# A change to a kernel

A Trainium2 kernel in Tile. Each change is traced through the code before it is run; then its result is given, and at the end why.

## The inputs

From the reference program:

~~~python
D_MODEL = 1024
BATCH = 1
SEQ = 512
DEPTH = 2
GRID_W = 64
CTX_LEN = 256
N_EVEN = (DEPTH + 1) // 2
N_ODD = DEPTH // 2
EPS = 1e-6
FOURIER_GROUPS = 4
FOURIER_GROUP_DIM = 128
FOURIER_WIDTH = FOURIER_GROUPS * FOURIER_GROUP_DIM
CONV_GROUPS = 4
CONV_WIDTH = 512
CONV_K = 3
EVEN_IN = FOURIER_WIDTH + 3 * CONV_WIDTH
EVEN_OUT = FOURIER_WIDTH + CONV_WIDTH
N_HEADS = 16
N_KV_HEADS = 4
GQA_GROUP = N_HEADS // N_KV_HEADS
HEAD_DIM = 64
Q_DIM = N_HEADS * HEAD_DIM
KV_DIM = N_KV_HEADS * HEAD_DIM
QKV_OUT = Q_DIM + 2 * KV_DIM
WINDOW = 128
ATT_BLOCK = 128
ROPE_BASE = 10000.0
ROPE_PAIRS_PER_AXIS = HEAD_DIM // 4
NEG_INF = -1e30
N_GROUPS = 4
EXPERTS_PER_GROUP = 8
N_EXPERTS = N_GROUPS * EXPERTS_PER_GROUP
TOP_K = 2
D_FF_EXPERT = 512
MOE_BLOCK = 128
kernel_name = "hybrid_fourier_conv_swa_hmoe_dit"
_drawn_inputs = setup_inputs
def setup_inputs(seed: int = 0) -> dict:
    key = jax.random.key(seed)
    ks = jax.random.split(key, 24)
    D = D_MODEL
    def nrm(k, shape, s):
        return jax.random.normal(k, shape, jnp.float32) * s
    return {
        "x": nrm(ks[0], (BATCH, SEQ, D), 1.0),
        "c": nrm(ks[1], (BATCH, D), 1.0),
        "ctx": nrm(ks[2], (BATCH, CTX_LEN, D), 1.0),
        "c_ctx": nrm(ks[3], (D,), 1.0),
        "w_mod": nrm(ks[4], (DEPTH, D, 6 * D), 0.5 * D ** -0.5),
        "b_mod": nrm(ks[5], (DEPTH, 6 * D), 0.01),
        "norm_mix_g": 1.0 + nrm(ks[6], (DEPTH, D), 0.02),
        "norm_ffn_g": 1.0 + nrm(ks[7], (DEPTH, D), 0.02),
        "w_in_even": nrm(ks[8], (N_EVEN, D, EVEN_IN), D ** -0.5),
        "conv_w": nrm(ks[9], (N_EVEN, CONV_K, CONV_WIDTH), CONV_K ** -0.5),
        "w_out_even": nrm(ks[10], (N_EVEN, EVEN_OUT, D), EVEN_OUT ** -0.5),
        "w_qkv": nrm(ks[11], (N_ODD, D, QKV_OUT), D ** -0.5),
        "q_norm_g": 1.0 + nrm(ks[12], (N_ODD, HEAD_DIM), 0.02),
        "k_norm_g": 1.0 + nrm(ks[13], (N_ODD, HEAD_DIM), 0.02),
        "sink_logit": nrm(ks[14], (N_ODD, N_HEADS), 1.0),
        "w_o": nrm(ks[15], (N_ODD, Q_DIM, D), Q_DIM ** -0.5),
        "w_router_g": nrm(ks[16], (DEPTH, D, N_GROUPS), D ** -0.5),
        "b_router_g": nrm(ks[17], (DEPTH, N_GROUPS), 0.01),
        "w_router_e": nrm(ks[18], (DEPTH, D, N_EXPERTS), D ** -0.5),
        "b_router_e": nrm(ks[19], (DEPTH, N_EXPERTS), 0.01),
        "w1": nrm(ks[20], (DEPTH, N_EXPERTS, D, D_FF_EXPERT), D ** -0.5),
        "w3": nrm(ks[21], (DEPTH, N_EXPERTS, D, D_FF_EXPERT), D ** -0.5),
        "w2": nrm(ks[22], (DEPTH, N_EXPERTS, D_FF_EXPERT, D), D_FF_EXPERT ** -0.5),
    }
def setup_inputs(seed=0):
    import zlib
    import numpy as np
    out = dict(_drawn_inputs(seed))
    spreads = {}
    factors = {'ctx': 2.875,
     'b_mod': 2.83,
     'norm_mix_g': 3.422,
     'norm_ffn_g': 3.579,
     'q_norm_g': 23.656,
     'k_norm_g': 22.098,
     'sink_logit': 8.0,
     'b_router_g': 31.098,
     'b_router_e': 7.757}
    for name, (base, spread) in spreads.items():
        noise = np.random.default_rng([zlib.crc32(name.encode()), seed]).standard_normal(out[name].shape)
        drawn = base * np.exp(spread * noise) if base else spread * noise
        out[name] = __import__('jax').numpy.asarray(drawn.astype(out[name].dtype))
    for name, factor in factors.items():
        out[name] = (out[name] * factor).astype(out[name].dtype)
    return out
~~~

## The kernel

This version passes the check below. Parts that the changes do not touch are left out, as marked.

~~~python
import math
from contextlib import contextmanager
import numpy as np
import concourse.bass as bass
import concourse.tile as tile
from concourse import mybir
from concourse.bass import ds
F32 = mybir.dt.float32
F32R = mybir.dt.float32r
BF = mybir.dt.bfloat16
I32 = mybir.dt.int32
AF = mybir.ActivationFunctionType
ALU = mybir.AluOpType
AX = mybir.AxisListType
PSUM = bass.MemoryType.PSUM
DRAM = bass.MemoryType.DRAM
D = 1024
L = 512
LC = 256
NE = 32
# ... lines 21 to 24 left out
TWICE = 5
# ... lines 26 to 70 left out
def body(tc, I, out, upto=None, dbg=None):
    nc = tc.nc
    V, S, G, T, Y = nc.vector, nc.scalar, nc.gpsimd, nc.tensor, nc.sync
    def pool(name, bufs=1, side="left", space=None):
# ... lines 75 to 101 left out
    small = pool("small", 2)
# ... lines 103 to 119 left out
    epst = stat.tile([128, 1], F32, name="epst")
    V.memset(epst, EPS)
    rsq = stat.tile([128, 2, 4], F32, name="rsq")
    def slot(i, shape, dt=F32):
        return R0.tile(shape, dt, name=f"w{i}")
    def rstd_steps(ss, n, div, bias=None, out=None):
        v = small.tile([128, n], F32, name=f"rv{n}")
        V.tensor_scalar(v, ss, 1.0 / div, EPS if bias is None else bias, op0=ALU.mult, op1=ALU.add)
        s = small.tile([128, n], F32, name=f"rs{n}")
        S.activation(s, ss, AF.Sqrt, bias=epst if bias is None else bias, scale=1.0 / div)
        yield
        r = small.tile([128, n], F32, name=f"rr{n}")
        V.reciprocal(r, s)
        t = small.tile([128, n], F32, name=f"rt{n}")
        V.scalar_tensor_tensor(t, r, -0.5, r, op0=ALU.mult, op1=ALU.mult)
        V.tensor_mul(t, t, v)
        r2 = small.tile([128, n], F32, name=f"rq{n}") if out is None else out
        V.scalar_tensor_tensor(r2, t, 1.5, r, op0=ALU.add, op1=ALU.mult)
        yield r2
    def rstd_of(ss, n, div):
        return list(rstd_steps(ss, n, div))[-1]
    def rows_and_logits(m, xm, hq, a2, b2, ws, crow, route, h2dst, wk, psum):
        xv = xm.rearrange("t (p k) -> t k p", k=8)
        parts, last = isinstance(h2dst, list), m == route.NT - 1
        h2 = hq.tile([128, D], F32, name="h2", bufs=2 if parts else 3)
# ... lines 145 to 154 left out
        for hf in range(2):
# ... lines 156 to 169 left out
        if parts:
            hi, lo = h2dst[m]
# ... lines 172 to 189 left out
        def f(shape, dt=F32):
# ... lines 191 to 206 left out
    class Route:
# ... lines 208 to 249 left out
        def tiles(self, m0, m1):
# ... lines 251 to 261 left out
            def first():
                V.scalar_tensor_tensor(k.rearrange("p m g e -> p (m g) e"), d.rearrange("p m g e -> p (m g) e"), 0.0,
                                       K("ew")[:, None, :].to_broadcast([128, n * 4, 8]), op0=ALU.is_equal, op1=ALU.mult)
# ... lines 265 to 322 left out
        def rest(self, psum):
# ... lines 324 to 339 left out
            def experts():
                X = t([32, 32])
                xc = t([32, 1])
                V.scalar_tensor_tensor(X, place[0:32], K("pcol", 32), i32[0:32], op0=ALU.is_equal, op1=ALU.mult)
                V.tensor_reduce(xc, X, axis=AX.X, op=ALU.add)
# ... lines 345 to 362 left out
            if quads:
# ... lines 364 to 368 left out
                V.tensor_reduce(place, cmp, axis=AX.X, op=ALU.add)
# ... lines 370 to 379 left out
            V.tensor_reduce(nb, gt, axis=AX.X, op=ALU.add)
# ... lines 381 to 409 left out
            V.tensor_reduce(gs, eg, axis=AX.X, op=ALU.add)
# ... lines 411 to 414 left out
            V.tensor_reduce(dd, dm, axis=AX.X, op=ALU.add)
# ... lines 416 to 440 left out
            V.tensor_reduce(tot, lim, axis=AX.X, op=ALU.add)
# ... lines 442 to 444 left out
            for i in range(0, 32, 8):
                V.tensor_tensor(cmp_, ci[0:1, None, :].to_broadcast([1, 8, 32]),
                                K("iota", 1)[:, i:i + 8, None].to_broadcast([1, 8, 32]), op=ALU.is_le)
                V.tensor_reduce(ef[:, i:i + 8], cmp_, axis=AX.X, op=ALU.add)
# ... lines 449 to 485 left out
    def overflow(layer, NT, tb, wt, w7, w8, mps, near):
        n_it = tc_value(tb["tot"][0:1, 0:1], 0, 12)
        with tc.If(n_it > 0):
# ... lines 489 to 493 left out
            xo = w7[:, 0:D]
            V.memset(xo, 0.0)
            with tc.For_i(0, n_it, 1) as it:
# ... lines 497 to 509 left out
                xt = w7[:, D:2 * D].rearrange("p (k t) -> p k t", k=8)
                if near["h2"]:
                    for hf in range(2):
                        p = mps.tile([128, 4, 128], F32, name="tp", bufs=2)
                        for q4 in range(4):
                            for i in range(4 * NT):
                                T.matmul(p[:, q4, :], near["h2"][i % NT][i // (2 * NT)].rearrange("t (p k) -> t k p", k=8)[:, hf * 4 + q4, :].bitcast(F32), oh[:, i % (2 * NT), :],
# ... lines 517 to 520 left out
                else:
                    p = mps.tile([128, 2], F32, name="tp", bufs=2)
# ... lines 523 to 532 left out
                    G.indirect_dma_start(out=xo, out_offset=None, in_=h2_d, in_offset=bass.IndirectOffsetOnAxis(ap=gi[:, 0:1], axis=0),
                                         bounds_check=NT * 128 - 1, oob_is_err=False)
                    xv = xo.rearrange("t (p k) -> t k p", k=8)
                    for hf in range(2):
                        p = mps.tile([128, 4, 128], F32, name="tp", bufs=2)
# ... lines 538 to 540 left out
                ps = [mps.tile([128, 512], F32, name=f"p{i}") for i in range(2)]
# ... lines 542 to 546 left out
                h = w7[:, 3 * D:3 * D + 512]
# ... lines 548 to 550 left out
                p = mps.tile([128, 4, 128], F32, name="tp", bufs=2)
                for k in range(4):
                    T.transpose(p[:, k, :], hv[:, k, :], ident)
                ht = w7[:, 3 * D + 512:].rearrange("p (k t) -> p k t", k=4)
                V.tensor_copy(ht, p)
                yo = w7[:, 2 * D:3 * D]
                pz = [mps.tile([128, 512], F32, name=f"yp{i}") for i in range(2)]
# ... lines 558 to 565 left out
                for m in range(NT):
# ... lines 567 to 569 left out
                    p = mps.tile([128, 128], F32, name="tp", bufs=2)
                    T.transpose(p, oh[:, m], ident)
                    V.tensor_copy(oh[:, m], p)
                    for hf in range(2):
                        hs = slice(hf * 512, hf * 512 + 512)
                        p = mps.tile([128, 512], F32, name="cp", bufs=2)
# ... lines 576 to 578 left out
            if not near["late"]:
                for m in range(NT):
                    for hf in range(2):
                        near["done"](m, hf, None)
    def tc_value(ap, lo, hi):
        return nc.values_load(ap, min_val=lo, max_val=hi, skip_runtime_bounds_check_because="bounded by the shapes")
    def moe(layer, NT, tb, ring, mp, mps, near):
        nslot = len(ring)
        W = {}
        issued = []
# ... lines 589 to 594 left out
        last = order[-1]
        steps = [(j, NE // 2) if near["spill"] and j == TWICE else (j,) for j in order]
# ... lines 597 to 599 left out
        after = dict(zip(order, order[1:]))
# ... lines 601 to 605 left out
        late = nslot - 1
        at = list(range(late)) + [0, 1, 2, 3, late]
        for i in range(len(at), 3 * NE):
            at.append(at[i - nslot])
# ... lines 610 to 615 left out
        def load(n):
            while queue:
# ... lines 618 to 627 left out
                todo = []
                for ab in pair:
                    name, t = names[j][ab], ring[at[i + ab % 2]]
                    if wn == "w2" and j == last:
                        w = src[wn][layer, name].rearrange("o (p k) f -> (o p) k f", p=128)
                        v = t.rearrange("p (k f) -> p k f", k=4)
                        for h, a, b in ((0, 0, 4), (1, 0, 2), (1, 2, 4)) if NT == 4 else ((0, 0, 4), (1, 0, 4)):
                            hs = slice(h * 512, h * 512 + 512)
                            todo.append((h * 4 + a, v[:, a:b, hs], w[:, a:b, hs]))
                    else:
                        w = src[wn][layer, name].rearrange("o (p k) f -> (o p) (k f)", p=128)
                        for a, b in ((0, 4), (4, 6), (6, 8)) if wn == "w3" and j == last and NT == 4 else ((0, 4), (4, 8)):
                            todo.append((a, t[:, a * 512:b * 512], w[:, a * 512:b * 512]))
                    W[j, wn, ab] = t.rearrange("p (k f) -> p k f", k=8 if wn != "w2" else 4)
                if near["spill"] or i != late - 1:
                    todo.sort(key=lambda x: x[0])
                for _, t, w in todo:
                    issued.append(Y.dma_start(t, w).ins)
                    if j == last or 12 < len(issued) <= 24:
                        tc.add_manual_dep(issued[-1], issued[-2].name,
                                          mybir.DependencyInfo(mybir.DependencyClass.NoSync, mybir.DependencyReason.DATA), reason="order")
                    if len(issued) in near["held"]:
                        tc.add_manual_dep(issued[-1], near["held"][len(issued)].ins.name,
                                          mybir.DependencyInfo(mybir.DependencyClass.Sync, mybir.DependencyReason.DATA), reason="pace")
# ... lines 652 to 658 stand in the diff
                                 bounds_check=NT * 128 - 1, oob_is_err=False)
        def one_hot(j):
            OT[j] = mp.tile([128, NT * 128], F32R, name="ot", bufs=3 if near["h2"] else 2)
            for h in range(NT // 2):
                near["mark"] = V.tensor_scalar(OT[j][:, h * 256:h * 256 + 256], near["iota"], near["tok"][h][:, j:j + 1], None, op0=ALU.is_equal)
        def tokens_slots(j):
            p = mps.tile([128, 4, 128], F32, name="tp", bufs=2)
            for m in range(4):
                T.transpose(p[:, m, :], OT[j][:, m * 128:(m + 1) * 128].bitcast(F32), ident)
            oh = mp.tile([128, 4, 128], F32R, name="oh")
            S.copy(oh, p)
            return oh
        def take(oh, hf):
            if near["h2"]:
                if not hf:
                    near["xr"] = mp.tile([128, D], F32, name="xr")
                p = mps.tile([128, 512], F32, name="tp", bufs=2)
                ks = [(m, i) for m in range(2) for i in range(2)] + [(m, i) for i in range(2) for m in (2, 3)]
                for n, (m, i) in enumerate(ks):
                    T.matmul(p, oh[:, m, :], near["h2"][m][i][:, hf * 512:hf * 512 + 512], start=n == 0, stop=n == 7)
                S.copy(near["xr"][:, hf * 512:hf * 512 + 512], p)
            return near["xr" if near["h2"] else "xg"].rearrange("t (p k) -> t k p", k=8)
        def turn(j, xr, hf):
            p = mps.tile([128, 4, 128], F32, name="tp", bufs=2)
            for q in range(4):
                T.transpose(p[:, q, :], xr[:, hf * 4 + q, :], ident)
            if near["h2"]:
                for q in range(4):
                    modulate(X[j][:, hf * 4 + q, :], p[:, q, :], hf * 4 + q)
            else:
                S.copy(X[j][:, hf * 4:hf * 4 + 4, :], p)
        def modulate(out, p, k):
            return S.activation(out, p, AF.Identity, bias=near["md"][:, 0, k:k + 1], scale=near["md"][:, 1, k:k + 1])
        def rows(j, hf, py_, between=lambda: None):
            ys = py_[hf]
            hs = slice(hf * 512, hf * 512 + 512)
            if j == last and NT > 4:
                V.tensor_mul(ys, ys, near["xg"][:, hs])
            elif NT > 4:
                yc = mp.tile([128, 512], F32, name="sg", bufs=2)
                V.scalar_tensor_tensor(yc, ys, near["gsc"][:, j:j + 1], near["grow"][1][:, hs], op0=ALU.mult, op1=ALU.mult)
                V.scalar_tensor_tensor(ys, ys, tb["gs"][:, j:j + 1], near["grow"][0][:, hs], op0=ALU.mult, op1=ALU.mult)
                V.tensor_add(ys, ys, yc)
            elif j == last and hf:
                Yr[j, hf] = [mp.tile([128, 512], F32, name="sg", bufs=2)]
                V.scalar_tensor_tensor(Yr[j, hf][0], ys, tb["gs"][:, j:j + 1], near["grow"][0][:, hs], op0=ALU.mult, op1=ALU.mult)
                return between()
            else:
                V.scalar_tensor_tensor(ys, ys, tb["gs"][:, j:j + 1], near["grow"][0][:, hs], op0=ALU.mult, op1=ALU.mult)
            Yr[j, hf] = [mp.tile([128, 512], F32R, name=f"y{hf}{i}", bufs=2 if both else 1) for i in range(2)]
            hi = S.copy(Yr[j, hf][0], ys)
            between()
            V.tensor_sub(Yr[j, hf][1], ys, Yr[j, hf][0].bitcast(F32))
            return hi
        def add(js, hf, m):
            xs = near["x1"][m][:, hf * 512:hf * 512 + 512]
            p = mps.tile([128, 512], F32, name="cp", bufs=2)
            js = js if isinstance(js, tuple) else (js,)
            for n, j in enumerate(js):
                for i, y in enumerate(Yr[j, hf]):
                    ot = OT[j][:, m * 128:(m + 1) * 128]
                    T.matmul(p, ot if len(Yr[j, hf]) > 1 else ot.bitcast(F32), y, start=n == 0 and i == 0, stop=n == len(js) - 1 and y is Yr[j, hf][-1])
            return V.tensor_add(xs, xs, p)
# ... lines 722 to 725 left out
        def due(all_):
            n = [len(x) for x in left]
            todo = []
            for hf in range(2):
                if n[hf] and (all_ or not both or n[hf] == 2 or hf and n[0] == 1):
                    todo += [(tuple(left[hf]), hf, m) for m in range(NT)]
                    left[hf].clear()
            return todo
        def beyond():
            free = [ring[i] for i in at[3 * NE - nslot:3 * NE - 2]]
            overflow(layer, NT, tb, free[:4], *free[4:], mps, near)
            chain.clear()
        def step(n):
            js = steps[n]
            j, end = js[0], n + 1 == len(steps)
            nj = None if end else steps[n + 1][0]
# ... lines 742 to 748 stand in the diff
            with in_order(PE, chain=chain):
                for i, wn in enumerate(("w1", "w3")):
                    for b in js:
                        if b != j and i == 0:
                            X[b] = mp.tile([128, 8, 128], F32, name="xt", bufs=2 if both else 1)
                            for hf in range(2):
                                turn(b, take(None, hf), hf)
                            gather(after[b])
                        ps = mps.tile([128, 512], F32, name=f"{'p' if b == j else 'yp'}{i}")
                        for q in range(8):
                            for ab in range(ne):
                                rs = slice(ab * sl, ab * sl + sl)
                                T.matmul(ps[rs], X[b][:, q, rs], W[j, wn, ab][:, q, :], start=q == 0, stop=q == 7)
                        if i == 0:
                            H[b] = mp.tile([128, 512], F32, name="sg", bufs=2)
                            si = S.activation(H[b], ps, AF.Silu)
                        else:
                            P1[b] = ps
                    used[0] += ne
                    fill()
                    if end and not near["late"] and i == 0:
                        adds(4)
            if near["h2"] and not end:
                one_hot(nj)
            for b in js:
                V.tensor_mul(H[b], H[b], P1[b])
            if end:
# ... lines 776 to 782 stand in the diff
                    V.scalar_tensor_tensor(f, near["grow"][1], near["gsc"][:, j:j + 1], f, op0=ALU.mult, op1=ALU.add)
            with in_order(PE, chain=chain):
                def middle(b):
                    hv = H[b].rearrange("t (p k) -> t k p", k=4)
                    p = mps.tile([128, 4, 128], F32, name="tp", bufs=2)
                    for q in range(4):
# ... lines 789 to 801 stand in the diff
                        oh = tokens_slots(nj)
                        adds(2)
                        take(oh, 0)
                        adds(2)
                        middle(j)
                        xr = take(oh, 1)
                        adds(2)
                        X[nj] = X_
                        turn(nj, xr, 0)
                        adds(2)
                        turn(nj, xr, 1)
                    else:
                        X[nj] = X_
# ... lines 815 to 819 left out
                        for b in js:
                            middle(b)
                        adds(len(todo))
                for b in js:
                    py_ = [mps.tile([128, 512], F32, name=f"{'yp' if b == j else 'p'}{i}") for i in range(2)]
                    for q in range(8):
                        hf = q // 4
                        for ab in range(ne):
                            rs = slice(ab * sl, ab * sl + sl)
                            T.matmul(py_[hf][rs, :], HT[b][:, q % 4, rs], W[j, "w2", ab][:, q % 4, hf * 512:hf * 512 + 512],
                                     start=q % 4 == 0, stop=q % 4 == 3)
                        if end and not near["late"]:
                            if q == 3:
                                rows(j, 0, py_)
                            if q > 5:
                                near["done"](q - 6, 0, add(j, 0, q - 6))
                    if not end:
                        for hf in range(2):
                            rows(b, hf, py_)
# ... lines 839 to 845 stand in the diff
            return py_
        def run(rest):
            X[0] = mp.tile([128, 8, 128], F32, name="xt", bufs=2 if both else 1)
            if not near["h2"]:
                near["held"].update({i: gather(0) for i in (13,)})
            one_hot(0)
            if near["h2"]:
                for f in near["lower"]:
                    lo = f()
                    tc.add_manual_dep(lo.ins, near["mark"].ins.name,
                                      mybir.DependencyInfo(mybir.DependencyClass.NoSync, mybir.DependencyReason.DATA), reason="order")
                    near["mark"] = lo
            with in_order(mybir.EngineType.PE, chain=near["chain"]):
                if near["h2"]:
                    oh = tokens_slots(0)
                    idle(4, lambda shape: mps.tile(shape, F32, name="cp", bufs=2))
                else:
                    oh = None
                for hf in range(2):
                    xr = take(oh, hf)
                for hf in range(2):
                    turn(0, xr, hf)
            if not near["h2"]:
                gather(order[1])
            with tc.issue_after(near["mark"].ins):
                rest()
            fill()
            for n in range(len(steps)):
# ... lines 874 to 881 stand in the diff
                        near["done"](m, 1, add(last, 1, m))
            if not near["late"]:
                beyond()
        return fill, run
    fdp = pool("fdp")
    sil = fdp.tile([128, 8, 32], F32, name="sil")
    G.memset(sil, 0.0)
    craw = fdp.tile([128, 2, 8], F32, name="craw")
    S.dma_start(craw[:, 0, :], I["c"].rearrange("b (p k) -> (b p) k", k=8))
    S.dma_start(craw[:, 1, :], I["c_ctx"].rearrange("(p k) -> p k", k=8))
    S.activation(sil[:, :, 0:2].rearrange("p k s -> p s k"), craw, AF.Silu)
    bm = fdp.tile([128, 512], F32, name="bm")
    G.memset(bm, 0.0)
    class ModFeed:
        def __init__(self, groups, psum_tile, whole=True):
            self.whole = whole
            self.todo = [(l, g, q) for l, g in groups for q in range(4)]
# ... lines 899 to 901 left out
        def load(self, i):
            if self.ld < len(self.todo):
                l, g, q = self.todo[self.ld]
                w = slot(i, [128, 2, 2048])
                src = I["w_mod"][l].rearrange("(p k) n -> p k n", k=8)[:, 2 * q:2 * q + 2, g * 2048:(g + 1) * 2048]
                for h in ((0, 1), (1, 2)) if self.whole and self.ld == 3 else ((0, 2),):
                    r = (Y if self.ld < 4 or not self.whole else G).dma_start(w[:, h[0]:h[1]], src[:, h[0]:h[1]])
                self.wt[self.ld] = (w, i)
                self.ld += 1
                return r.ins
        def step(self, again=-1):
            if self.cp >= len(self.todo):
                return
            l, g, q = self.todo[self.cp]
            w, i = self.wt.pop(self.cp)
            self.cp += 1
            if q == 0:
                bsrc = I["b_mod"][l, g * 2048:(g + 1) * 2048].rearrange("(q n) -> q n", q=4)
                for s in range(2):
                    G.dma_start(bm[s:128:32, :], bsrc)
            first, last = (q == 0, q == 3) if self.whole else (True, True)
            if first:
                self.ps = self.psum_tile()
            for kk in range(2):
                k = 2 * q + kk
                for cb in range(4):
                    T.matmul(self.ps[cb * 32:cb * 32 + 32, :], sil[:, k, :], w[:, kk, cb * 512:cb * 512 + 512],
                             start=first and kk == 0, stop=last and kk == 1)
            if again is not None:
                self.load(i if again < 0 else again)
            if last:
                self.sum = V.tensor_add(bm, self.ps, bm)
            if q == 3:
                for s in range(2):
                    G.dma_start(mod_d[l, s, g * 2048:(g + 1) * 2048].rearrange("(q n) -> q n", q=4), bm[s:128:32, :])
    class SumFeed:
        def __init__(self, layer, vectors, room):
            self.layer, self.rooms, self.at = layer, [room], 0
            self.acc = room.tile([128, D], F32, name="acc")
            self.todo = [(v, k) for v in vectors for k in range(8)]
            self.w = []
            self.ld = 0
            self.more()
        def more(self, *rooms):
# ... lines 946 to 948 left out
        def tile(self):
            self.at += 1
            return self.rooms[self.at % len(self.rooms)].tile([128, D], F32, name="mw", bufs=2)
        def load(self):
            if self.ld < len(self.todo):
                v, k = self.todo[self.ld]
                self.ld += 1
                self.w.append(self.tile())
                G.dma_start(self.w[-1], I["w_mod"][self.layer].rearrange("(p k) n -> p k n", k=8)[:, k, v * D:(v + 1) * D])
        def step(self):
            v, k = self.todo.pop(0)
# ... lines 960 to 968 left out
        def steps(self, n):
            for _ in range(min(n, len(self.todo))):
                self.step()
        def finish(self, v):
            ps, b = psB([128, 512]), self.tile()
            rows = b[0:64:32, 0:512]
            G.dma_start(rows, I["b_mod"][self.layer, v * D:(v + 1) * D].rearrange("(q n) -> q n", q=2))
# ... lines 976 to 979 left out
            G.dma_start(mod_d[self.layer, 0, v * D:(v + 1) * D].rearrange("(q n) -> q n", q=2), rows)
    xsrc = [I["x"][0, m * 128:(m + 1) * 128, :] for m in range(4)] + [I["ctx"][0, m * 128:(m + 1) * 128, :] for m in range(2)]
    pp = pool("ps0", space=PSUM)
    def psA(shape):
        return pp.tile(shape, F32, name="A", bufs=2)
    def psB(shape):
        return pp.tile(shape, F32, name="B", bufs=3)
# ... lines 987 to 994 left out
    def load_x():
        if len(xts) < 6:
            xts.append(st.tile([128, D], F32, name="xt", bufs=4))
            queue.append(Y.dma_start(xts[-1], xsrc[len(xts) - 1]).ins)
# ... lines 999 to 1002 left out
    for i in range(2):
        queue.append(feed.load(i))
# ... lines 1005 to 1010 left out
    for m in range(6):
        xt = xts[m]
        ss = small.tile([128, 1], F32, name="ss")
        S.activation(psA([128, D]), xt, AF.Square, accum_out=ss)
        r = rstd_of(ss, 1, D)
# ... lines 1016 to 1018 left out
        for hf in range(2):
# ... lines 1020 to 1022 left out
            if hf:
                S.copy(dst[:, hf * 4:hf * 4 + 4, c0:c0 + 128], p)
# ... lines 1025 to 1028 left out
        if m == 1:
            load_x()
            load_x()
            for i in range(2, 4):
                queue.append(feed.load(i))
# ... lines 1034 to 1037 left out
    wraw = slot(0, [128, 8, 512])
    for c0, c1 in ((0, 128), (128, 512)):
        Y.dma_start(wraw[:, :, c0:c1], wv[:, :, c0:c1])
    feed.load(2)
    feed.load(3)
    def gains():
        V.tensor_scalar(A1, AB[:, :, 1, :], 1.0, None, op0=ALU.add)
        V.tensor_mul(A1, A1, gmix[:, None, :].to_broadcast([128, 2, 8]))
# ... lines 1046 to 1051 left out
    gains()
# ... lines 1053 to 1056 left out
    def split_pre(g):
        w = wraw[:, :, g * 128:(g + 1) * 128]
        S.copy(wpre[:, g, 0], w)
        (V if g else G).tensor_sub(wpre[:, g, 1], w, wpre[:, g, 0].bitcast(F32))
    for s, xn in ((0, xnl), (1, xnc)):
        if s == 0:
            split_pre(0)
        for k in range(8):
            E = G if s or k > 4 else V
            if s == 0 and k > 4:
                V.tensor_scalar(hhi[s][:, k, :], xn[:, k, :], A1[:, s, k:k + 1], AB[:, s, 0, k:k + 1], op0=ALU.mult, op1=ALU.add)
            else:
                mm["hi", s, k] = S.activation(hhi[s][:, k, :], xn[:, k, :], AF.Identity, bias=AB[:, s, 0, k:k + 1], scale=A1[:, s, k:k + 1])
            E.tensor_scalar(xn[:, k, :], xn[:, k, :], A1[:, s, k:k + 1], AB[:, s, 0, k:k + 1], op0=ALU.mult, op1=ALU.add)
            E.tensor_sub(hlo[s][:, k, :], xn[:, k, :], hhi[s][:, k, :].bitcast(F32))
    close(st)
    ym = [R1a.tile([128, 2, 8, 256], F32R, name=f"r{i}") for i in range(2)]
    def put_y(g, pieces):
        if len(ym) == 2:
            ym.append(R1a.tile([128, 2, 8, 256], F32R, name="r2"))
        for i, v in enumerate(pieces):
            S.copy(ym[i][:, 0, g, :], v)
            V.tensor_sub(ym[i][:, 1, g, :], v, ym[i][:, 0, g, :].bitcast(F32))
    sp = pool("sp", side="right")
    tp = pool("ptmp")
    cw = tp.tile([128, 3, 4], F32, name="cw")
# ... lines 1083 to 1098 left out
    def proj_pre():
        ps = [psA([128, L + LC]) for _ in range(2)]
        for s in range(2):
            for g in range(2):
                if s == 0 and g == 1:
                    with tc.issue_after(mm["hi", 0, 4].ins):
                        split_pre(1)
                out = ps[g][:, s * L:L + s * LC]
                for i, (w, h) in enumerate(((0, hhi), (1, hhi), (0, hlo))):
                    for k in range(8):
                        mm["last"] = T.matmul(out, wpre[:, g, w, k, :], h[s][:, k, :], start=k == 0 and i == 0, stop=k == 7 and i == 2)
            if s == 0:
                with tc.issue_after(mm["last"].ins):
                    feed.step()
        return ps
    def proj(wr):
        ps = psA([128, L + LC])
        for kh in range(2):
            w = wr(kh * 4)
            whi = tp.tile([128, 4, 128], F32R, name="whi", bufs=3)
            S.copy(whi, w)
            wlo = tp.tile([128, 4, 128], F32R, name="wlo", bufs=3)
            V.tensor_sub(wlo, w, whi.bitcast(F32))
            for q in range(4):
                k = kh * 4 + q
                for i, (wt, ht) in enumerate(((whi, hhi), (whi, hlo), (wlo, hhi))):
                    T.matmul(ps[:, 0:L], wt[:, q, :], ht[0][:, k, :], start=k == 0 and i == 0, stop=k == 7 and i == 2)
                    mm["last"] = T.matmul(ps[:, L:], wt[:, q, :], ht[1][:, k, :], start=k == 0 and i == 0, stop=k == 7 and i == 2)
        return ps
    def four_a(g):
        ps = pre[g] if g < 2 else proj(lambda k0: wraw[:, k0:k0 + 4, g * 128:(g + 1) * 128])
        aT = tp.tile([128, L + LC + 4], F32, name="t3", bufs=2)
        S.copy(aT[:, 0:L + LC], ps)
        return aT
    def four_b(g, aT):
        U = fp.tile([128, 6, 256], F32, name="U")
        for mm in range(3):
# ... lines 1136 to 1139 left out
            S.copy(U[:, 2 * mm:2 * mm + 2, :], p)
# ... lines 1141 to 1167 left out
    for g in range(4):
        aT = four_a(g)
        if g:
            with tc.issue_after(mm["last"].ins):
                feed.step()
        if g == 0:
            with tc.issue_after(mm["last"].ins):
# ... lines 1175 to 1178 left out
        sums.steps(g)
# ... lines 1180 to 1185 left out
    def router_loads(layer, t, E, places):
# ... lines 1187 to 1194 left out
        for s_, place in enumerate(places):
            md.append(place.rearrange("p (a k) -> p a k", a=2))
            E.dma_start(md[s_], mod_d[layer, s_, 3 * D:5 * D].rearrange("(a p k) -> p a k", a=2, k=8))
# ... lines 1198 to 1200 left out
    for j in range(4):
        wr4 = wconv[j]
        pc = proj(lambda k0: wr4[:, k0:k0 + 4, 1, :])
        if prev is not None:
# ... lines 1205 to 1208 left out
            sums.more(cp)
# ... lines 1210 to 1212 left out
        csb = tp.tile([128, L + LC + 4], F32, name="t3", bufs=2)
        S.copy(csb[:, 0:L + LC], pc)
        feed.step()
        sums.steps(3)
        load_conv(j + 1)
        if j == 2:
            wout = load_wout(0, 3)
            whl0 = [slot(2, [128, 8, 512], F32R)]
            for k in range(8):
                S.copy(whl0[0][:, k, :], wout[:, k, :])
            rw0 = fdp.tile([128, 512], F32, name="bm")
            rw0 = router_loads(0, rw0, G, [rw0[:, 336:352], rw0[:, 352:368]])
# ... lines 1225 to 1232 left out
        sums.steps(3)
        pb = proj(lambda k0: wr4[:, k0:k0 + 4, 0, :])
        if j == 3:
            whl0.append(slot(1, [128, 8, 512], F32R))
# ... lines 1237 to 1242 left out
        sums.steps(3)
    close(cp, tp, sp, hp)
    def mixer_out(layer, NT, lhs, raws, whls, x1, psA, psB, hq, rq, mk_route, h2dst, mdp, rw=None):
# ... lines 1246 to 1259 left out
        def row(wk, name, src, eng=Y, bufs=1):
            t = wk.tile([128, src.shape[0]], F32, name=name, bufs=bufs)
# ... lines 1262 to 1264 left out
        for hf in range(2):
            wraw, whl = raws(hf), whls[hf]
            for j in range(8 if wraw is not None else 0):
                S.copy(whl[0][:, j, :], wraw[:, j, :])
                V.tensor_sub(whl[1][:, j, :], wraw[:, j, :], whl[0][:, j, :].bitcast(F32))
            rl = {}
            def tile(m):
                nonlocal gr, a2, b2, gfr, route
                s = 0 if m < 4 else 1
                if m in (0, 4):
                    gr = row(rq, "gr", mod_d[layer, s, 2 * D + hf * 512:2 * D + hf * 512 + 512], Y if hf or layer else G, bufs=2)
                    if hf and NT > 4:
                        E = G if m else Y
                        if m:
                            a2 = gfr
                        else:
                            a2 = row(hq, "a2", mod_d[layer, s, 4 * D:5 * D], E)
                            gfr = row(rq, "gfr", I["norm_ffn_g"][layer])
                            V.scalar_tensor_tensor(a2, a2, 1.0, gfr, op0=ALU.add, op1=ALU.mult)
                            t = row(hq, "h2", mod_d[layer, 1, 4 * D:5 * D], bufs=3)
                            V.scalar_tensor_tensor(gfr, t, 1.0, gfr, op0=ALU.add, op1=ALU.mult)
                        b2 = row(hq, "b2", mod_d[layer, s, 3 * D:4 * D], E)
                    if not hf:
                        router(s)
                if hf:
                    if m == 0:
                        route = mk_route()
                    rl[m] = rows_and_logits(m, x1[m], hq, a2, b2, ws[s], crow[s], route, h2dst, rq, psB)
                    if m == NT - 1:
                        next(rl[m])
                ps = psA([128, 512])
                for j in range(8):
                    if j == 4:
                        yield
                    for i, (a, b) in enumerate(((0, 0), (1, 0), (0, 1))):
                        T.matmul(ps, lhs(m, a, j), whl[b][:, j, :], start=j == 0 and i == 0, stop=j == 7 and i == 2)
                if layer == 0 and hf == 0 and m < 2:
                    feed.step()
                hs = slice(hf * 512, hf * 512 + 512)
                V.tensor_mul(ps, ps, gr)
                V.tensor_add(x1[m][:, hs], x1[m][:, hs], ps)
                yield
# ... lines 1307 to 1314 left out
            for m in range(NT):
                with in_order(*((PE, DVE) if m else (PE,)), chain=chain):
# ... lines 1317 to 1324 left out
                    for a, b in zip(cuts, cuts[1:]):
                        if b == m:
                            going.append(route.tiles(a, b))
                            next(going[-1])
            with in_order(PE, DVE, chain=chain):
# ... lines 1330 to 1332 left out
                going.append(route.tiles(cuts[-2], NT))
# ... lines 1334 to 1345 left out
    x1 = [x1p.tile([128, D], F32, name=f"x{m}") for m in range(6)]
# ... lines 1347 to 1352 left out
    def mk_route0():
        rt0.append(slot(0, [128, 4096]))
# ... lines 1355 to 1375 left out
    def shifted(mp, tb, n, m):
        r = [tb["tok"]]
        for i in range(1, n):
            r.append(mp.tile([128, 17], F32, name=f"tok{i}"))
# ... lines 1380 to 1382 left out
    mps = pool("mps", space=PSUM)
# ... lines 1384 to 1386 left out
    mx_ = R1a.tile([128, 4, D], F32, name="r2")
    qkv = I["w_qkv"][0].rearrange("(p k) n -> p k n", k=8)
    def split_to(wraw, whi, wlo, E, ks=range(8)):
        for k in ks:
            S.copy(whi[:, k, :], wraw[:, k, :])
            E.tensor_sub(wlo[:, k, :], wraw[:, k, :], whi[:, k, :].bitcast(F32))
        return [(whi[:, k, :], wlo[:, k, :]) for k in range(8)]
    wkv = []
    wraw = r0.rearrange("p (k n) -> p k n", k=8)
    def kv_weights():
        Y.dma_start(gmix, I["norm_mix_g"][1].rearrange("(p k) -> p k", k=8))
        for s_ in range(2):
            Y.dma_start(AB[:, s_, :, :], mod_d[1, s_, 0:2048].rearrange("(a p k) -> p a k", a=2, k=8))
# ... lines 1400 to 1405 stand in the diff
        ACT = mybir.EngineType.Activation
        def square(m, hf):
# ... lines 1408 to 1444 stand in the diff
        s = 0 if m < 4 else 1
        xv = xn.rearrange("t (p k) -> t k p", k=8)
        for hf in range(2):
            p = psum([128, 4, 128])
            for q in range(4):
                T.transpose(p[:, q, :], xv[:, hf * 4 + q, :], ident)
            for q in range(4):
                k = hf * 4 + q
                if hf:
                    scaled.append(S.activation(hf_[:, k, :], p[:, q, :], AF.Identity, bias=AB[:, s, 0, k:k + 1], scale=A1[:, s, k:k + 1]))
                else:
                    V.tensor_scalar(hf_[:, k, :], p[:, q, :], A1[:, s, k:k + 1], AB[:, s, 0, k:k + 1], op0=ALU.mult, op1=ALU.add)
    near = {"chain": route.chain, "quads": 0, "late": row_scale, "more": kv_weights, "h2": None, "spill": 1, "x1": x1, "xg": mx_[:, 0, :], "grow": [mx_[:, 1, :], mx_[:, 2, :]],
            "iota": slots_iota(mp)}
    G.memset(near["xg"], 0.0)
    near["held"] = {13: route.wrote}
    fill, run = moe(0, 6, tb, ring, mp, mps, near)
    fill(6)
    def cps(shape):
        return mps.tile(shape, F32, name="cp", bufs=2)
    near["tok"] = shifted(mp, tb, 3, 16)
    tb["ex"] = mp.tile([1, 32], I32, name="ex")
    def rest0():
        for s_ in range(2):
            S.dma_start(near["grow"][s_], brow(mod_d[0, s_, 5 * D:6 * D]))
# ... lines 1470 to 1476 left out
    close(mps, R1b, R1a, mp)
# ... lines 1478 to 1483 left out
    with tc.issue_after(near["done"].ins):
# ... lines 1485 to 1491 left out
    def split_w(wraw):
        lo, hi = [[wp.tile([128, 640], F32R, name="P", bufs=16)[:, 0:512] for _ in range(8)] for _ in range(2)]
        for k in range(8):
            S.copy(hi[k], wraw[:, k, :])
        for k in range(8):
            V.tensor_sub(lo[k], wraw[:, k, :], hi[k].bitcast(F32))
        return list(zip(hi, lo))
# ... lines 1499 to 1502 left out
    def psA(shape):
        return pp.tile(shape, F32, name="A", bufs=2)
    def psB(shape):
        return pp.tile(shape, F32, name="B", bufs=3)
    def qk_norm_rope(ps, nh, a, m, wk, rope, dst):
# ... lines 1508 to 1510 left out
        ss = small.tile([128, nh], F32, name=f"ss{nh}")
        V.tensor_reduce(ss, sq.rearrange("p (h d) -> p h d", d=64), axis=AX.X, op=ALU.add)
# ... lines 1513 to 1516 left out
        if rope:
# ... lines 1518 to 1524 left out
            G.tensor_add(o, o, t)
# ... lines 1526 to 1528 left out
        S.copy(dst[:, :, 0].bitcast(F32R), dst[:, :, 1])
        (G if nh == 8 and m < 2 else V).tensor_sub(dst[:, :, 1], dst[:, :, 1], dst[:, :, 0])
# ... lines 1531 to 1539 left out
    def st_norm(m):
        if m < 2:
            hf_ = hfs[m]
        else:
            xn = cb.tile([128, D], F32, name="xn", bufs=2)
            ss = small.tile([128, 1], F32, name="ss")
            S.activation(xn, x1[m], AF.Square, accum_out=ss)
            S.activation(xn, x1[m], AF.Copy, scale=rstd_of(ss, 1, D))
            hf_ = cb.tile([128, 8, 128], F32, name="hf")
            modulated(m, xn, hf_, psB)
        st, ms = toks(m)
        hi = S.copy(hhi[st][:, :, ms], hf_)
        if m == 0:
            tc.add_manual_dep(scaled[4].ins, hi.ins.name, mybir.DependencyInfo(mybir.DependencyClass.NoSync, mybir.DependencyReason.DATA), reason="order")
        (G if m else V).tensor_sub(hlo[st][:, :, ms], hf_, hhi[st][:, :, ms].bitcast(F32))
    kro = {}
    late_kv = []
    def st_kv(m):
        ps = proj_qkv(m, [(wkv[0][0][:, k, :], wkv[0][1][:, k, :]) for k in range(8)], lambda a, b, c: (a, c, b) if m else (a, b, c))
        def after(wk):
            S.copy(vts[m], ps[:, 256:512])
# ... lines 1561 to 1565 left out
        else:
            late_kv.append(after)
    def st_kt(m):
        ms = slice(m * 128, (m + 1) * 128)
        for part in range(2):
# ... lines 1571 to 1573 left out
            S.copy(kS[part][0:64, :, ms], p)
            (V.tensor_copy)(kS[part][64:128, :, ms], p)
    raw0 = load_qkv(0, 3)
    for i in range(8):
        if i == 4:
            hc = slot(0, [128, 2, 8, LC], F32R)
            hhi.append(hc[:, 0])
            hlo.append(hc[:, 1])
# ... lines 1582 to 1590 left out
    def st_q(G_, m):
        if m == 0:
            raw = raw0 if G_ == 0 else load_qkv(G_ * 512, 3)
            wq[G_] = split_to(raw, slot(1, [128, 8, 512], F32R), slot(2, [128, 8, 512], F32R), V) if G_ else split_w(raw)
            qS.append(slot(3 * G_, [128, 8, L], F32R))
# ... lines 1596 to 1601 left out
    def st_qt(G_, m):
        for hf in range(2):
# ... lines 1604 to 1606 left out
            (S.copy if hf else V.tensor_copy)(qS[G_][:, hf * 4:hf * 4 + 4, m * 128:(m + 1) * 128], p)
# ... lines 1608 to 1623 left out
    def s_begin(n):
        nm = small.tile([128, 8], F32, name="nm")
        ls = small.tile([128, 8], F32, name="ls")
        st_[n] = [[], nm, ls, None, None]
    def s_head(n, c):
# ... lines 1629 to 1631 left out
        P = wp.tile([128, 640], F32, name="P", bufs=16)
        Ps.append(P)
# ... lines 1634 to 1656 left out
    def s_end(n):
        G_ = n // 4
        nm, ls = st_[n][1:3]
        es = small.tile([128, 8], F32, name="es")
# ... lines 1661 to 1667 left out
    def pv_tile(n, t):
# ... lines 1669 to 1675 left out
        for gl in range(2):
# ... lines 1677 to 1681 left out
            (V.tensor_copy if gl and t % 2 else S.copy)(d, p.rearrange("p i q -> p (i q)"))
            pt.append(d)
        st_[n].append(pt)
# ... lines 1685 to 1695 left out
    def pv_scale(n):
# ... lines 1697 to 1703 left out
        S.copy(scale[n], p.rearrange("p i q -> p (i q)"))
    def pv_end(n):
# ... lines 1706 to 1710 left out
        S.copy(hs, ov)
# ... lines 1712 to 1731 left out
    wov = I["w_o"][0].rearrange("(G gl i d) n -> gl d G i n", G=2, gl=2, i=4)
# ... lines 1733 to 1740 left out
    h2hi = h2p.tile([128, 2, D], F32R, name="h2hi")
    h2lo = R1.tile([128, 4, D], F32R, name="r2")
    h2s = [(x1p.tile([128, D], F32R, name=f"x{4 + m}") if m < 2 else h2hi[:, m - 2, :], h2lo[:, m, :]) for m in range(4)]
# ... lines 1744 to 1746 left out
    def mk_route1():
        rt1.append(slot(1, [128, 4096]))
# ... lines 1749 to 1756 left out
    mps = pool("mps2", space=PSUM)
# ... lines 1758 to 1760 left out
    near = {"chain": route.chain, "quads": QUADS, "done": store, "late": None, "held": {}, "h2": h2s, "md": route.md, "lower": route.lower, "spill": 0, "x1": x1, "grow": [mp.tile([128, D], F32, name="grow")], "iota": slots_iota(mp)}
# ... lines 1762 to 1779 left out
    data = {n: np.ascontiguousarray(inputs[n]) for n in _INS}
# ... lines 1781 to 1789 left out
~~~

## The check

Each version is built for the chip and then run in the instruction-level simulator with its race detector on. The run must end, and the outputs must be finite and agree with the reference within bounds. A version can fail by a data race, a semaphore race, a deadlock, NaN or inf, wrong values, a read of memory that it has not written, or a refusal by the build. The simulator fills memory that was never written with NaN and refuses most reads of bytes that still belong to an earlier tile. Tile gives a tile its slot at its first write; tiles of one tag take their slots in the order in which the code first writes them, while other ready work may be reordered; a deadlock over slots is found when the kernel is built.

## Change 1, to the kernel above

~~~diff
--- before.py
+++ after.py
@@ -652,7 +652,7 @@
                     if 2 < len(issued) <= (14 if near["spill"] else 8):
                         tc.add_manual_dep(issued[-1], issued[-3].name,
                                           mybir.DependencyInfo(mybir.DependencyClass.Sync, mybir.DependencyReason.DATA), reason="pace")
-        X, OT, Yr = {}, {}, {}
+        X, OT, Yr, last_two = {}, {}, {}, []
         def gather(j):
             return G.indirect_dma_start(out=near["xg"], out_offset=None, in_=h2_d,
                                  in_offset=bass.IndirectOffsetOnAxis(ap=tb["gi"][:, j:j + 1], axis=0),
@@ -742,7 +742,8 @@
             ne = len(members(j))
             sl = 128 // ne
             H, P1, HT = {}, {}, {}
-            todo = due(end or len(js) > 1)
+            alone = near["late"] and n + 2 == len(steps)
+            todo = due(end or alone or len(js) > 1)
             def adds(k):
                 for _ in range(min(k, len(todo))):
                     add(*todo.pop(0))
@@ -776,7 +777,8 @@
                 if near["late"]:
                     beyond()
                 if near["late"]:
-                    S.activation(small.tile([128, 1], F32, name="rs1"), epst, AF.Sqrt)
+                    with tc.issue_after(si.ins):
+                        S.activation(small.tile([128, 1], F32, name="rs1"), epst, AF.Sqrt)
                 if NT > 4:
                     f = near["xg"]
                     V.tensor_scalar(f, near["grow"][0], tb["gs"][:, j:j + 1], None, op0=ALU.mult)
@@ -789,13 +791,18 @@
                         T.transpose(p[:, q, :], hv[:, q, :], ident)
                     HT[b] = mp.tile([128, 4, 128], F32, name="ht", bufs=2 if both else 1)
                     S.copy(HT[b], p)
-                if end:
+                if end and near["late"]:
+                    middle(j)
+                    last_two.append(todo[0][0] + (j,))
+                    add(todo[0][0], 0, 5)
+                    add(todo[0][0], 0, 4)
+                    one_hot(j)
+                    with tc.issue_after(issued[-1]):
+                        near["more"]()
+                elif end:
                     adds(2)
                     middle(j)
                     adds(len(todo))
-                    if near["late"]:
-                        with tc.issue_after(issued[-1]):
-                            near["more"]()
                 else:
                     X_ = mp.tile([128, 8, 128], F32, name="xt", bufs=2 if both else 1)
                     if near["h2"]:
@@ -839,7 +846,7 @@
                             left[hf].append(b)
                     elif near["late"]:
                         rows(b, 0, py_)
-                    if b and not near["h2"]:
+                    if b and not near["h2"] and not end:
                         one_hot(b)
                 used[0] += ne
                 fill()
@@ -874,8 +881,8 @@
                 py_ = step(n)
             with in_order(mybir.EngineType.PE, mybir.EngineType.DVE):
                 if near["late"]:
-                    hi = rows(last, 1, py_, lambda: [add(last, 0, m) for m in range(2)])
-                    near["late"](hi, lambda m, hf: add(last, hf, m))
+                    hi = rows(last, 1, py_, lambda: add(last_two[0], 0, 0))
+                    near["late"](hi, lambda m, hf: add(last if m > 3 and not hf else last_two[0], hf, m))
                 else:
                     rows(last, 1, py_, lambda: [near["done"](m, 0, add(last, 0, m)) for m in range(2, NT)])
                     for m in range(NT):
@@ -1400,6 +1407,7 @@
         for h in range(2):
             Y.dma_start(wraw[:, h * 4:h * 4 + 4], qkv[:, h * 4:h * 4 + 4, 1024:1536])
         wkv.append((slot(1, [128, 8, 512], F32R), slot(2, [128, 8, 512], F32R)))
+        gains()
         for k in range(2):
             S.copy(wkv[0][0][:, k, :], wraw[:, k, :])
     def row_scale(hi, add):
@@ -1408,37 +1416,43 @@
             S.activation(mp.tile([128, 512], F32, name="sg", bufs=2), x1[m][:, hf * 512:hf * 512 + 512], AF.Square, accum_out=rsq[:, m, hf:hf + 1])
         def bias(m):
             V.tensor_scalar(rsq[:, m, 2:3], rsq[:, m, 0:1], 1.0 / D, EPS, op0=ALU.mult, op1=ALU.add)
+        def split(*ks):
+            for k in ks:
+                if k > 1:
+                    S.copy(wkv[0][0][:, k, :], wraw[:, k, :])
+                G.tensor_sub(wkv[0][1][:, k, :], wraw[:, k, :], wkv[0][0][:, k, :].bitcast(F32))
+        def first(m):
+            hfs.append(hf_[m].rearrange("p (k t) -> p k t", k=8))
+            modulated(m, xn[m], hfs[m], lambda shape: mps.tile(shape, F32, name="tp", bufs=2))
         xn, hf_ = near["grow"], [mx_[:, 3], near["xg"]]
+        g = [rstd_steps(rsq[:, m, 1:2], 1, D, rsq[:, m, 2:3], rsq[:, m, 3:4]) for m in range(2)]
         with in_order(ACT):
             square(0, 0)
-            square(1, 0)
-            for k in range(2, 8):
-                (S.copy if k < 4 else G.tensor_copy)(wkv[0][0][:, k, :], wraw[:, k, :])
-            for k in range(8):
-                G.tensor_sub(wkv[0][1][:, k, :], wraw[:, k, :], wkv[0][0][:, k, :].bitcast(F32))
+            add(1, 0)
+            split(0, 1, 2, 3)
             add(0, 1)
             square(0, 1)
             bias(0)
-            g = [rstd_steps(rsq[:, m, 1:2], 1, D, rsq[:, m, 2:3], rsq[:, m, 3:4]) for m in range(2)]
-            add(1, 1)
-            gains()
             next(g[0])
-            square(1, 1)
-            add(2, 0)
+            split(4, 5)
             next(g[0])
             S.activation(xn[0], x1[0], AF.Copy, scale=rsq[:, 0, 3:4])
+            square(1, 0)
+            add(1, 1)
+            square(1, 1)
             bias(1)
             next(g[1])
-            add(2, 1)
+            split(6, 7)
+            add(2, 0)
             next(g[1])
             S.activation(xn[1], x1[1], AF.Copy, scale=rsq[:, 1, 3:4])
-        for m in range(2):
-            add(3, m)
-            hfs.append(hf_[m].rearrange("p (k t) -> p k t", k=8))
-            modulated(m, xn[m], hfs[m], lambda shape: mps.tile(shape, F32, name="tp", bufs=2))
-        for m in range(4, 6):
-            for hf in range(2):
-                near["done"] = add(m, hf)
+        for m, hf in ((2, 1), (3, 0), (3, 1)):
+            add(m, hf)
+        first(0)
+        for m, hf in ((4, 1), (5, 1), (4, 0)):
+            add(m, hf)
+        near["done"] = add(5, 0)
+        first(1)
     hfs = []
     scaled = []
     def modulated(m, xn, hf_, psum):
~~~

### Trace

**Step 1. Hunks in order.**
- `last_two = []` is a Python list in `moe`.
- `alone = near["late"] and n + 2 == len(steps)` widens the flush of `due` in the penultimate step of layer 0.
- The dummy Sqrt, tag `rs1`, goes under `tc.issue_after(si.ins)`.
- The last step's late branch now does `middle(j)`, records `last_two`, does two adds (tag `cp`), calls `one_hot(j)` (tag `ot`), then `near["more"]()`.
- The trailing `one_hot(b)` is skipped when `end`.
- `run` passes `last_two[0]` to most final adds.
- `kv_weights` gains a `gains()` call, writing `A1`.
- `row_scale` reorders squares, weight splits, rstd steps, adds and `modulated`. Hi copies for k = 4..7 move from GpSimd to ScalarE.

**Step 2. Are all contributions added exactly once?** Call the penultimate expert P and the last one Z. In P's step `due` gets a true `all_`, so both `left` lists empty into `todo`. The step's rows then leave `left = [[P],[P]]`. In Z's step `due(True)` gives `((P,),0,0..5)` and `((P,),1,0..5)`, so `todo[0][0]` is `(P,)` and `last_two[0]` is `(P, Z)`. Direct adds put P into half 0 of tiles 5 and 4. Afterwards:
- `between` does (0,0) with the pair.
- `row_scale` does (1,0), (0,1), (1,1), (2,0), (2,1), (3,0), (3,1), (4,1), (5,1) with the pair.
- It does (4,0) and (5,0) with `last` alone, through `last if m > 3 and not hf`.

That is twelve targets, each receiving P once and Z once. The unused `todo` entries are exactly those the pair covers. The sum is complete.

**Step 3. Could P's step itself hold two experts?** Then `last_two[0]` would have three members against two `y` buffers. The lines that form `order` are left out. `steps` pairs `TWICE`, which is 5, with 16, and nothing printed places 5 next to last. The question stays on an unseen line and carries little weight.

**Step 4. Do the `y` tiles have room?** `Yr[P,hf]` and `Yr[Z,hf]` must coexist, so `bufs=2 if both else 1` must give two. The definition of `both` is left out. The paired step in layer 0 already runs `rows` for both members before any add, and the `due` test `n[hf] == 2` exists only for `both`, so two buffers belong to this layer. Middle trips: with counts [2,1], half 0 flushes a pair; with [1,2], half 1 flushes. In P's step everything older is consumed by `adds(len(todo))` before P's `w2` matmuls. `rows(Z,0)` in Z's step and `rows(Z,1)` after it take slots whose former readers are all traced in P's step. No slot cycle results.

**Step 5. `ot` has two slots in layer 0.** `one_hot(P)` runs at the end of P's step and takes the slot of P-2. `one_hot(Z)` now runs in the middle of Z's step and takes the slot of the expert before P, whose last adds were in P's step because of `alone`. `OT[P]` keeps the other slot until the last pair add. Z's first reader is the `between` add, after the write. It is not rewritten later, since `not end` blocks the second call. Its inputs `near["tok"][h]`, h = 0..2, and `near["iota"]` are not changed between the new and old positions.

**Step 6. PSUM groups.** `add((P,Z),…)` issues four F32R matmuls: start on n=0, i=0 and stop on Z's low half. One `cp` tile of 512 fp32 is one bank, and two `cp` buffers alternate. The skill page on PSUM says that the first matmul clears the bank's bits and later ones add; no other group opens inside the bank. `yp0` and `yp1` have other tags.

**Step 7. The dummy Sqrt edge.** `si` is bound in the `i == 0` pass of the same `step` call, before `if end`. The edge runs from a later ScalarE instruction back to an earlier one, so it makes no cycle. Its tile is write-only and the `rs1` tag has two buffers: dummy, g[0], g[1]. Nothing waits for a future reader.

**Step 8. `gains()` moved.** Does it read before its data? `kv_weights` first issues the DMAs of `gmix` and `AB`, and `gains()` follows the `wraw` loads. Its printed lines need `AB` and `gmix` only. First consumers of `A1` are in `modulated`, traced later. `issue_after(issued[-1])` touches only SP instructions, so `gains` gets no odd edge; its wait on DMAs behind the last weight load depends only on matmuls already traced.

**Step 9. The weight split.** `kv_weights` makes high parts 0 and 1. `split(0,1,2,3)` copies 2 and 3 and subtracts 0..3; `split(4,5)` and `split(6,7)` finish. Each `S.copy` precedes its `G.tensor_sub` in the trace. All eight low parts are written, operands are in SBUF, and GpSimd touches no PSUM. ScalarE waiting for `wraw` in its chain cannot close a loop, since that DMA needs nothing traced later.

**Step 10. Statistics.** `square(0,0)` follows the complete add (0,0). `add(0,1)`, `square(0,1)` and `bias(0)` precede `next(g[0])`. Tile 1: `add(1,0)` is done early, then `square(1,0)`, `add(1,1)`, `square(1,1)`, `bias(1)`, `next(g[1])`. Creating both generators at the top executes nothing. Every rsq column is written before its read: column 0 before `bias`, columns 1 and 2 before the first step, column 3 before the Copy. x1[0] and x1[1] are final when squared, as both halves used pair adds.

**Step 11. Overwritten rows.** `xn[m]` is `near["grow"][m]`; its last reads made `f` in Z's step. `first(1)` writes `near["xg"]`, last read by the `tensor_mul` in `rows(last,1)`. Both writes come after in the trace, and the tracked overlap orders them.

**Step 12. The manual edge `scaled[4]` to `hi`.** Four entries come from `first(0)`, so `scaled[4]` is still the first ScalarE op of `first(1)`, and it must follow the copy of `hfs[0]`. Could that copy wait on something behind `scaled[4]`? The copy needs `first(0)` and the home of `hhi`, whose pool is left out. If it lies over `mp`, it waits for the final adds. These now all precede `first(1)` on PE and DVE, so none sits behind it. `first(1)` uses both `tp` buffers, and no later `mps` tile exists. `near["done"]` is now `add(5,0)`, the last add, though no longer after every DVE op; operations behind it still have tracked dependencies.

**Step 13. Layer 1.** `near["late"]` is None, so `alone` is falsy, and `elif end` keeps `adds(2)`, `middle`, and the rest. The skipped `one_hot` was already off with `h2`.

**Step 14. Weighing.** No fault is found in the printed lines. The riskiest new access is the joint read of `Yr[P,hf]` and `OT[P]` beside Z's tiles at the very end; `todo = due(end or alone or len(js) > 1)` closes it by freeing the older slots one step earlier. The residue is the unseen `order`, `both` and the home of `hhi`. The forecast is that the version will pass.

Verdict before the run: it passes the check (chance of passing: 84 in 100).

### Result

The version passed the check.

## Why change 1 passed

A near version read memory that it had not written, or went out of bounds:

~~~text
RuntimeError: Attempt to read data for sbuf tensor w1_5902 (id: 472) accessed memory that's potentially conflicting with
  - w1_2786 (line 124, 
~~~

From that version to this one:

~~~diff
--- before.py
+++ after.py
@@ -1419,16 +1419,16 @@
         def split(*ks):
             for k in ks:
-                S.copy(wkv[0][0][:, k, :], wraw[:, k, :])
+                if k > 1:
+                    S.copy(wkv[0][0][:, k, :], wraw[:, k, :])
+                G.tensor_sub(wkv[0][1][:, k, :], wraw[:, k, :], wkv[0][0][:, k, :].bitcast(F32))
         def first(m):
             hfs.append(hf_[m].rearrange("p (k t) -> p k t", k=8))
             modulated(m, xn[m], hfs[m], lambda shape: mps.tile(shape, F32, name="tp", bufs=2))
         xn, hf_ = near["grow"], [mx_[:, 3], near["xg"]]
-        for k in range(8):
-            G.tensor_sub(wkv[0][1][:, k, :], wraw[:, k, :], wkv[0][0][:, k, :].bitcast(F32))
         g = [rstd_steps(rsq[:, m, 1:2], 1, D, rsq[:, m, 2:3], rsq[:, m, 3:4]) for m in range(2)]
         with in_order(ACT):
             square(0, 0)
             add(1, 0)
-            split(2, 3)
+            split(0, 1, 2, 3)
             add(0, 1)
             square(0, 1)
~~~

The place easiest to break is the weight split in `row_scale`. The old code wrote all high parts before any `G.tensor_sub` read them. The change breaks the work into `split(0, 1, 2, 3)`, `split(4, 5)` and `split(6, 7)`. What keeps it right is that for each `k > 1` the `S.copy(wkv[0][0][:, k, :], ...)` stands just before the `G.tensor_sub` that reads the same slice. For k = 0 and 1 the copies stand in `kv_weights`, which the last step calls through `near["more"]()` before `run` calls `near["late"]`.

The near version ran all eight subtractions before `with in_order(ACT)`, while the copies for k = 2 to 7 came later in the code. Tile's dependencies follow the order of tracing, so six reads had no writer ahead of them. The high parts are in `slot(1, ...)`, a tile named `w1`. The message names a read of `w1_5902` over bytes of `w1_2786`, which fits the still unwritten slices; its text is cut, so the exact slice is only likely. The rule comes from the code, the stated check and the message. The adds balance too: twelve targets, ten by the pair, two by each expert separately.

On a chip. No chip run of this version is shown, and a pass in the simulator leaves that open.

The trace in hindsight. The forecast was right. Step 9 decided it: "Each `S.copy` precedes its `G.tensor_sub` in the trace", with all eight parts counted. Step 2 is false in one phrase, "The unused `todo` entries are exactly those the pair covers": the direct adds pop nothing, so all twelve entries stay unused, of which the pair covers ten and direct adds of P cover (0,5) and (0,4), half first. The total of twelve stands. Step 14 ranked the `Yr` and `OT` read as riskiest, whereas the run that failed points to the split. Steps 3, 4 and 12 rested partly on left-out lines: `order`, `both` and the home of `hhi`. The pass settles those doubts for the simulator only.

To carry over. When a split into high and low parts is cut into pieces and moved, check for every index, those copied in another function included, that the high copy is traced before the subtraction that reads it.
